# A change to a kernel

A Trainium2 kernel in raw Bass. Each change is traced through the code before it is run; then its result is given, and at the end why.

## The inputs

From the reference program:

~~~python
D_MODEL = 1024
BATCH = 1
SEQ = 256
DEPTH = 2
CHUNK = 64
N_A_LAYERS = DEPTH // 2
N_B_LAYERS = DEPTH - N_A_LAYERS
EPS = 1e-6
MA_HEADS = 8
MA_QK = 64
MA_V = D_MODEL // MA_HEADS
MA_CONV = 4
MA_QK_COLS = 2 * MA_HEADS * MA_QK
MA_PROJ = MA_QK_COLS + 2 * D_MODEL + 2 * MA_HEADS
SB_HEADS = 16
SB_DIM = D_MODEL // SB_HEADS
SB_BLOCK = 128
PEER_HEADS = 8
PEER_NKEYS = 128
PEER_EXPERTS = PEER_NKEYS * PEER_NKEYS
PEER_QDIM = 256
PEER_TOPK = 16
PEER_BLOCK = 128
N_EVEN = (DEPTH + 1) // 2
N_ODD = DEPTH // 2
DIFF_HEADS = 4
DIFF_QK_DIM = 64
DIFF_V_DIM = 2 * DIFF_QK_DIM
ATTN_Q_BLOCK = 128
MOBA_HEADS = 4
MOBA_HEAD_DIM = 128
MOBA_BLOCK = 256
MOBA_TOPK = 3
MOBA_Q_CHUNK = 64
DIFF_QK_W = DIFF_HEADS * 2 * DIFF_QK_DIM
DIFF_V_W = DIFF_HEADS * DIFF_V_DIM
MOBA_W = MOBA_HEADS * MOBA_HEAD_DIM
HY_IN_W = 2 * DIFF_QK_W + DIFF_V_W + 3 * MOBA_W
HY_MIX_W = DIFF_V_W + MOBA_W
GLA_HEADS = 4
GLA_K_W = D_MODEL // 2
GLA_V_W = D_MODEL
GLA_DK = GLA_K_W // GLA_HEADS
LN_EPS = 1e-5
def setup_inputs(seed=0):
    out = dict(first_inputs(seed))
    for name, value in second_inputs(seed + 1).items():
        if name != "x":
            out[name + "_2"] = value
    return out
def setup_inputs(seed=0):
    import zlib
    import numpy as np
    out = dict(_drawn_inputs(seed))
    spreads = {}
    factors = {'ada_b': 3.009,
     'norm_mix_g': 5.918,
     'norm_ffn_g': 4.028,
     'ma_hnorm_g': 7.322,
     'kv_ada_b': 8.0,
     'kv_norm_g': 7.892,
     'k_norm_g': 8.0,
     'sb_q_norm_g': 8.0,
     'diff_lambda_2': 2.998,
     'diff_subln_2': 30.19,
     'gla_b_gate_2': 8.0,
     'gla_norm_2': 26.594}
    for name, (base, spread) in spreads.items():
        noise = np.random.default_rng([zlib.crc32(name.encode()), seed]).standard_normal(out[name].shape)
        drawn = base * np.exp(spread * noise) if base else spread * noise
        out[name] = jnp.asarray(drawn.astype(out[name].dtype))
    for name, factor in factors.items():
        out[name] = (out[name] * factor).astype(out[name].dtype)
    return out
~~~

## The kernel

This version passes the check below. Parts that the changes do not touch are left out, as marked.

~~~python
import math
import numpy as np
import concourse.bass as bass
from concourse import mybir
from concourse.alu_op_type import AluOpType as ALU
from contextlib import ExitStack
D = 1024
T = 256
TB = T // 128
RING = 4
SPLITS = 4
EPS = 1e-6
# ... lines 13 to 24 left out
FIRST = {}
# ... lines 26 to 32 left out
ADA_ROWS = len(ADA_POS) // 8
TAIL = 3
SPLIT_TURNS = (0, 1, 2, 4, 5, 6, 7, 8)
NORMS = {"mix0": (0, 0, 1), "ffn0": (1, 3, 4), "kv": (2, 8, 9), "mix1": (3, 6, 7), "ffn1": (4, 11, 12)}
LN_TURNS = {6: 0, 7: 1, 8: 2}
# ... lines 38 to 57 left out
def build(nc, io, out):
# ... lines 59 to 66 left out
    with ctx:
# ... lines 68 to 76 left out
        hTsplit = sbuf("hT_split", [128, 2, 8, T], fp32r)
# ... lines 78 to 80 left out
        mods = sbuf("mods", [128, ADA_ROWS, 8])
        gains = sbuf("gains", [128, len(NORMS), 8])
        silu_row = sbuf("silu_c_row", [128, D])
        ln_cols = sbuf("ln_columns", [128, 2 * len(LN_TURNS), 8])
# ... lines 85 to 88 left out
        ps = ctx.enter_context(nc.psum_tensor("ps", [128, 8, 512], fp32))
# ... lines 90 to 93 left out
        normed_low = arena[:, 0:2 * D].rearrange("p (c t) -> p c t", t=T)
        normed_tok = arena[:, 3 * D:5 * D].rearrange("p (c t) -> p c t", t=T)
        HIGH, REST = 0, 1
# ... lines 97 to 119 left out
        after_dve = Chain(dve, "dve_step_done")
# ... lines 121 to 133 left out
        mod_ready = sem("mod_ready")
        scale_ready = sem("scale_ready")
# ... lines 136 to 150 left out
        turned = sem("turned")
        turned_out = sem("turned_out")
# ... lines 153 to 166 left out
        def passes(out_, stationary, moving, start, stop):
            order = ((HIGH, HIGH), (HIGH, REST), (REST, HIGH))
# ... lines 169 to 172 left out
        def wide_passes(bank, stationary, moving, start, stop):
            pe.matmul(ps[:, bank, :].rearrange("p (k t) -> p k t", k=2), stationary(HIGH), moving, start=start, stop=stop, skip_group_check=True)
            return pe.matmul(ps[:, bank, 0:T], stationary(REST), moving[:, HIGH, :], start=False, stop=stop, skip_group_check=True)
# ... lines 176 to 181 left out
        def high(n, i=0, step=1):
# ... lines 183 to 186 left out
            act.activation(wsplit[:, n % SPLITS, HIGH, :], ring[:, slot(POS[n]), :], ACT.Copy).then_inc(high_ready, 1)
# ... lines 188 to 190 left out
        def rest(eng, n, i=0, step=1):
            eng.wait_ge(high_ready, i * step + (n + 1))
            w = wsplit[:, n % SPLITS]
            eng.tensor_tensor(w[:, REST, :], ring[:, slot(POS[n]), :], w[:, HIGH, :].bitcast(fp32), ALU.subtract).then_inc(split_ready, 1)
# ... lines 195 to 205 left out
        def outs_before(turn):
            return sum(OUT_GROUPS[:turn])
# ... lines 208 to 218 left out
        def lin_rows(n0, bank, turn=None, tail=False, split=None, split0=0, between=None, bank_free=None, rows_of=lambda part, c: hTsplit[:, part, c, :]):
# ... lines 220 to 256 left out
        def lin_cols(n, dst, i=0, step=1, turn=None, moving=hTsplit):
            pe.wait_ge(split_ready, i * step + (n + 1))
            w = wsplit[:, n % SPLITS]
            for c in range(8):
                chunk_split(turn, c)
                mm = passes(dst, lambda part: w[:, part, c * 128:(c + 1) * 128], lambda part: moving[:, part, c, :], c == 0, c == 7)
            mm.then_inc(tiles_used, 1)
        def first_two_cols(n, dst, second, turn):
            w, w2 = wsplit[:, n % SPLITS], wsplit[:, (n + 1) % SPLITS]
            pe.wait_ge(split_ready, n + 1)
            for c in range(8):
                chunk_split(turn, c)
                at = slice(c * 128, (c + 1) * 128)
                mm = passes(dst, lambda part: w[:, part, at], lambda part: hTsplit[:, part, c, :], c == 0, c == 7)
# ... lines 271 to 274 left out
                for part in (HIGH, REST):
                    pe.matmul(second, w2[:, HIGH, at], hTsplit[:, part, c, :], start=c == 0 and part == HIGH, stop=False, skip_group_check=True)
            pe.wait_ge(split_ready, n + 2)
            for c in range(8):
                mm = pe.matmul(second, w2[:, REST, c * 128:(c + 1) * 128], hTsplit[:, HIGH, c, :], start=False, stop=c == 7, skip_group_check=True)
            mm.then_inc(tiles_used, 1)
        def first_two_wide(n, bank, bank2, turn):
            w, w2 = wsplit[:, n % SPLITS], wsplit[:, (n + 1) % SPLITS]
            pe.wait_ge(split_ready, n + 1)
            for c in range(8):
                chunk_split(turn, c)
                at = slice(c * 128, (c + 1) * 128)
                mm = wide_passes(bank, lambda part: w[:, part, at], hTsplit[:, :, c, :], c == 0, c == 7)
# ... lines 288 to 291 left out
                pe.matmul(ps[:, bank2, :].rearrange("p (k t) -> p k t", k=2), w2[:, HIGH, at], hTsplit[:, :, c, :], start=c == 0, stop=False, skip_group_check=True)
            pe.wait_ge(split_ready, n + 2)
            for c in range(8):
                mm = pe.matmul(ps[:, bank2, 0:T], w2[:, REST, c * 128:(c + 1) * 128], hTsplit[:, HIGH, c, :], start=False, stop=c == 7, skip_group_check=True)
# ... lines 296 to 298 left out
        def gate_w_act(src):
            act.activation(gate_w(HIGH), src, ACT.Copy).then_inc(gate_w_high, 1)
        def gate_w_dve(n, src):
            dve.wait_ge(gate_w_high, n + 1)
            dve.tensor_tensor(gate_w(REST), src, gate_w(HIGH).bitcast(fp32), ALU.subtract).then_inc(gate_w_ready, 1)
# ... lines 304 to 324 left out
        def turn_pe(n, src=tok):
            ahead, ahead_bank, behind, bank = HOLDS.get(n, (0,) * 4)
            hold_pe(ahead, ahead_bank)
            for k, (tb, c0, c1) in enumerate(((0, 0, 4), (0, 4, 8), (1, 0, 2), (1, 2, 4), (1, 4, 6), (1, 6, 8))):
# ... lines 329 to 331 left out
                if k == 0 and n >= 1:
                    pe.wait_ge(turned_out, outs_before(n))
                for c in range(c0, c1):
                    mm = pe.transpose(turned_chunk(c)[:, tb * 128:(tb + 1) * 128], src[:, tb, c * 128:(c + 1) * 128], ident[:])
                if tb:
                    mm.then_inc(turned, 1)
            hold_pe(behind, bank)
        def turned_group(c0, c1):
            b, at = 4 + c0 // 2, T * (c0 % 2)
            return ps[:, b, at:at + T * (c1 - c0)].rearrange("p (c t) -> p c t", t=T)
        def turned_chunk(c):
            return ps[:, 4 + c // 2, T * (c % 2):T * (c % 2) + T]
        def turn_act(n):
            for c0, c1 in CHUNK_GROUPS:
                act.wait_ge(turned, 4 * n + c0 // 2 + 1)
                act.activation(hTsplit[:, HIGH, c0:c1], turned_group(c0, c1), ACT.Copy).then_inc(turned_out, 1)
        def turn_rest_dve(n):
            for m, (c0, c1) in enumerate(CHUNK_GROUPS):
                high, low = (hTsplit[:, k, c0:c1] for k in (HIGH, REST))
                dve.wait_ge(turned_out, outs_before(n) + (2 if m < 2 else m + 1))
                dve.tensor_tensor(low, turned_group(c0, c1), high.bitcast(fp32), ALU.subtract).then_inc(x_split_ready, 1)
        def affine_turn_act(n, scale, bias, normed):
            for c in range(8):
                if c % 2 == 0:
                    act.wait_ge(turned, 4 * n + c // 2 + 1)
                step = act.activation(normed[:, c], turned_chunk(c), ACT.Identity, scale=scale[:, c:c + 1], bias=bias[:, c:c + 1])
                if c == 0 or c % 2:
                    step.then_inc(turned_out, 1)
        def modulated_turn_act(n, norm, scaled, normed=normed_low):
            k, shift, _ = NORMS[norm]
            act.wait_ge(scale_ready, scaled)
            affine_turn_act(n, gains[:, k], mods[:, shift], normed)
        def norm_turn_dve(n, normed):
            for m, (c0, c1) in enumerate(CHUNK_GROUPS):
                high, low = (hTsplit[:, k, c0:c1] for k in (HIGH, REST))
                dve.wait_ge(turned_out, outs_before(n) + m + 1)
                after_dve(dve.tensor_copy(high, normed[:, c0:c1]))
                dve.tensor_tensor(low, normed[:, c0:c1], high.bitcast(fp32), ALU.subtract).then_inc(x_split_ready, 1)
        ss = stat[:, 10:14]
        rms_eps, ln_eps, second_bias = stat[:, 81:82], stat[:, 82:83], stat[:, 83:84]
        std = stat[:, 4:6]
        rstd = stat[:, 6:8]
        def sqrt_table_act():
            act.activation(stat[:, 8:9], ident[:, 0:1], ACT.Sqrt)
        def squares_count(k):
            return 4 * k - 2 if k else 0
        def rms_act(k, n0=None):
            def square(tb, at, columns):
                act.activation(tok[:, tb, columns], x[:, tb, columns], ACT.Square, accum_out=ss[:, at:at + 1]).then_inc(squares_ready, 1)
            def root(tb, squares, at, bias):
                act.wait_ge(squares_ready, squares_count(k) + squares)
                act.activation(std[:, tb:tb + 1], ss[:, at:at + 1], ACT.Sqrt, scale=1.0 / D, bias=bias).then_inc(rms_std, 1)
            sqrt_table_act()
            if k == 0:
                act.wait_ge(ones_set, 3)
                square(0, 0, slice(0, D))
                square(1, 1, slice(0, D))
# ... lines 389 to 414 left out
        def residual_dve(k, gate_k, gate, done_tiles, n0, rms=None, bank=0, scale=1.0):
            def gated(tb, columns):
                y = ps[:, bank + 2 * tb:bank + 2 * tb + 2, :].rearrange("p a b -> p (a b)")
                after_dve(dve.scalar_tensor_tensor(out=tok[:, tb, columns], in0=y[:, columns], scalar=scale, in1=gate[:, columns], op0=ALU.mult, op1=ALU.mult))
# ... lines 419 to 447 left out
        def ln_act(k, n0=None, turn=None, normed=None, beside=None):
            def root(tb):
                act.wait_ge(ln_var, 2 * k + tb + 1)
                act.activation(std[:, tb:tb + 1], agg[:, tb, 1:2], ACT.Sqrt, bias=ln_eps).then_inc(ln_std, 1)
# ... lines 452 to 456 left out
            r = LN_TURNS[turn]
# ... lines 458 to 464 left out
            affine_turn_act(turn, ln_cols[:, 2 * r], ln_cols[:, 2 * r + 1], normed)
# ... lines 466 to 504 left out
        def affine_steps_dve(k, turn):
            def times(tb):
                if tb == 0:
                    dve.wait_ge(turned, 4 * turn + 4)
# ... lines 509 to 558 left out
        def ada_dve(a, products):
# ... lines 560 to 564 left out
            if c == 7:
                dve.wait_ge(ada_used, a + 1)
                dve.tensor_tensor(mods[:, row, :], mods[:, row, :], dots[:, row % 2], ALU.add).then_inc(mod_ready, 1)
# ... lines 568 to 572 left out
        def first_mod_out_dve(bank):
            dve.wait_ge(mod_summed, 1)
            dve.tensor_tensor(mods[:, 0, :], mods[:, 0, :], ps[:, bank, 0:8], ALU.add).then_inc(mod_ready, 1)
# ... lines 576 to 584 left out
        def scale_dve(norm):
            k, _, scale = NORMS[norm]
            dve.wait_ge(mod_ready, scale + 1)
            dve.scalar_tensor_tensor(out=gains[:, k, :], in0=mods[:, scale, :], scalar=1.0, in1=gains[:, k, :], op0=ALU.add,
                                     op1=ALU.mult).then_inc(scale_ready, 1)
        gate_rows = nc.dram_tensor("gate_rows", (3 * D,), fp32).ap()
        def gate_row_out_sp(k):
            row = GATE_ROW[k]
            sp.wait_ge(mod_ready, row + 1)
            sp.dma_start(gate_rows[(k - 1) * D:k * D].rearrange("(c p) -> p c", p=128), mods[:, row, :], allow_slow_non_contiguous=True).then_inc(gate_spread, 16)
# ... lines 595 to 606 left out
        def gate_spread_pe(k, bank):
            row = GATE_ROW[k]
            pe.wait_ge(mod_ready, row + 1)
            for c in range(8):
                mm = pe.matmul(ps[:, bank + c // 4, (c % 4) * 128:(c % 4 + 1) * 128], mods[:, row, c:c + 1].broadcast_to([128, 128]), ident[:],
# ... lines 612 to 624 left out
        def dense_pe(n0, n, jbefore, turn_n):
            def up(j, p, i, wait, turn=None):
# ... lines 627 to 630 left out
                for c in range(8):
                    chunk_split(turn, c)
                    if j == n - 1:
                        mm = passes(first_of(up_bank(j)), lambda part: w[:, part, c * 128:(c + 1) * 128], lambda part: hTsplit[:, part, c, :], c == 0, c == 7)
                    else:
                        mm = wide_passes(up_bank(j), lambda part: w[:, part, c * 128:(c + 1) * 128], hTsplit[:, :, c, :], c == 0, c == 7)
# ... lines 637 to 667 left out
        def dense_act(n0, n, jbefore, pbefore):
# ... lines 669 to 678 left out
            def hidden_top(j, i, wait):
# ... lines 680 to 682 left out
                act.activation(hidden[:, j % 3, HIGH, :], activated[:, j % 3, :], ACT.Copy).then_inc(hidden_high, 1)
# ... lines 684 to 704 left out
        def dense_dve(n0, n, jbefore, pbefore, beside):
# ... lines 706 to 715 left out
            def hidden_rest(j, i):
                dve.wait_ge(hidden_high, i * PAIRS + (jbefore + j + 1))
                dve.tensor_tensor(hidden[:, j % 3, REST, :], activated[:, j % 3, :], hidden[:, j % 3, HIGH, :].bitcast(fp32),
# ... lines 719 to 769 left out
        ml_sc, ml_arg_r, ml_e_r, ml_p_r, ml_pv, ml_den_d, ml_th_r, ml_sq_r, ml_ss, ml_t1_r, ml_var_r, ml_std_r, ml_r_r, ml_spread, ml_x_r, ml_xh, ml_out = (
# ... lines 771 to 774 left out
        ML_T = FIRST["mlstm"]
        ML_O = FIRST["mlstm_out"]
# ... lines 777 to 781 left out
        def mlstm_pool():
# ... lines 783 to 788 left out
            rests_pool(ML_T + 1, 3)
            pool.wait_ge(ml_gate_dve, M_READY)
            pool.dma_start(ml_rows.rearrange("(h t) -> h t", t=T), ml_M).then_inc(ml_M_moved, 16)
            for n in range(ML_T + 4, ML_T + 6):
# ... lines 793 to 795 left out
            for n in range(ML_T + 6, ML_T + 10):
                rest(pool, n)
        def mlstm_pe():
# ... lines 799 to 806 left out
            for c in range(8):
                chunk_split(0, c)
                at = GATE_COLS * (c % 4)
                mm = passes(ps[0:GATE_COLS, 2, 0:T], lambda part: ml_gate_w(part)[:, c // 4, at:at + GATE_COLS], lambda part: hTsplit[:, part, c, :],
                            c == 0, c == 7)
            mm.then_inc(ml_gates, 1)
            for c in range(8):
# ... lines 814 to 817 left out
                lin_cols(ML_T + c, ps[:, QK_BANK[c], 0:T])
# ... lines 819 to 835 left out
            lin_rows(ML_T + 8, 0, between=beside_v)
            pe.wait_ge(ml_cols_ready, 1)
            def values(h):
                pe.wait_ge(ml_p_r, h + 1)
                if h >= 2:
                    pe.wait_ge(ml_t1_r, h - 1)
                p, v, o, sums = ml_p[:, h % 2], ml_v[:, :, 128 * h:128 * h + 128], ps[:, h % 2, :], ps[0:8, 2 + h // 4, :]
                pe.matmul(o[:, 0:T], v[:, 0], p[:, 0:T], start=True, stop=False, skip_group_check=True)
                pe.matmul(o[:, 128:T], v[:, 1], p[:, T:384], start=False, stop=True, skip_group_check=True).then_inc(ml_pv, 1)
                pe.matmul(sums[:, 0:T], ml_pick[:, h, :], p[:, 0:T], start=h % 4 == 0, stop=False, skip_group_check=True)
                pe.matmul(sums[:, 128:T], ml_pick[:, h, :], p[:, T:384], start=False, stop=h % 4 == 3, skip_group_check=True).then_inc(ml_den_d, 1)
            def squares(h):
                pe.wait_ge(ml_sq_r, h + 1)
                pe.matmul(ps[0:8, 2 + h // 4, T:2 * T], ml_pick[:, h, :], ml_sq[:, h % 2], start=False, stop=h % 4 == 3,
                          skip_group_check=True).then_inc(ml_ss, 1)
            def spread(h):
                pe.wait_ge(ml_r_r, h // 4 + 1)
                if h in (2, 6):
                    pe.wait_ge(ml_x_r, h if h == 2 else 4)
                pe.matmul(ps[:, 3 if h in (4, 5) else 2, T * (h % 2):T * (h % 2) + T], ml_sel[:, h, :], ml_r[:, h // 4, :], start=True, stop=True).then_inc(ml_spread, 1)
            for h in range(8):
                if h >= 2:
                    pe.wait_ge(ml_th_r, h - 1)
                lin_cols(ML_T + 16 + h, ps[:, 6 + h % 2, 0:T])
                if h == 0:
                    pe.wait_ge(ml_v_r, 2)
                if h == 7:
                    spread(0)
                    spread(1)
                values(h)
                if h < 6:
                    scores(h + 2)
                if h:
                    squares(h - 1)
            spread(2)
            spread(3)
            squares(7)
            pe.wait_ge(ml_p_r, 8)
            pe.wait_ge(ml_th_r, 8)
            def beside_out(c):
                if c == 2:
                    pe.wait_ge(ml_t1_r, 8)
                    for h in range(4, 8):
                        spread(h)
                if c == 3:
                    gate_spread_pe(0, 0)
            lin_rows(ML_O, 4, None, True, split=ml_out, between=beside_out, rows_of=mlstm_out)
        def mlstm_out(part, c):
            return hidden[:, c, part, :] if c < 3 else hTsplit[:, part, c, :]
        def mlstm_act():
# ... lines 886 to 888 left out
            act.activation(ml_gate_w(HIGH), ml_gate_src(), ACT.Copy).then_inc(gate_w_high, 1)
            modulated_turn_act(0, "mix0", 1)
            highs_act(ML_T, 3)
            act.wait_ge(ml_gate_dve, F_ABS)
            act.activation(ml_lnf, ml_lnf, ACT.Exp, scale=-1.0).then_inc(ml_gate_act, 1)
            act.wait_ge(ml_gate_act, F_EXP)
            act.activation(ml_lnf, ml_lnf, ACT.Ln, bias=1.0).then_inc(ml_gate_act, 1)
            def tap(c):
                act.wait_ge(tiles_used, ML_T + c + 1)
                act.activation(ml_y[:, c % 2, :], ps[:, QK_BANK[c], 0:T], ACT.Copy, scale=ml_conv_w[:, c, 3:4]).then_inc(ml_tap, 1)
# ... lines 899 to 910 left out
            high(ML_T + 3)
            for c in range(8):
                if c < 7:
# ... lines 914 to 916 left out
                    high(ML_T + c + 4)
                silu(c)
            highs_act(ML_T + 11, 2)
# ... lines 920 to 922 left out
            def decay(h):
# ... lines 924 to 926 left out
                for at, src, lo, tb in ((0, ml_arg, 0, 0), (128, ml_Mb, 128, 0), (T, ml_arg, 128, 1)):
                    step = act.activation(ml_e[:, h % 2, at:at + 128], src[:, h, lo:lo + 128], ACT.Exp, scale=-1.0, bias=ml_cols[:, tb, h:h + 1])
                step.then_inc(ml_e_r, 1)
            def out_high(h):
                act.wait_ge(ml_x_r, h + 1)
                if h == 3:
                    act.wait_ge(tiles_used, ML_T + 24)
                act.activation(mlstm_out(HIGH, h), ml_x[:, h % 2], ACT.Copy).then_inc(ml_xh, 1)
# ... lines 935 to 941 left out
            highs_act(ML_T + 13, 2)
            act.wait_ge(ml_gate_dve, M_SUM)
            act.activation(ml_nm, ml_sum, ACT.Exp, scale=-1.0).then_inc(ml_gate_act, 1)
            decay(0)
            highs_act(ML_T + 15, 2)
            decay(1)
            act.wait_ge(tiles_used, ML_T + 16)
            for tb in range(TB):
                act.activation(ml_v[:, tb], ps[:, 2 * tb:2 * tb + 2, :].rearrange("p a b -> p (a b)"), ACT.Copy).then_inc(ml_v_r, 1)
            highs_act(ML_T + 17, 2)
            for h in range(8):
                act.wait_ge(tiles_used, ML_T + 16 + h + 1)
                if h >= 2:
                    act.wait_ge(ml_t1_r, h - 1)
                act.activation(ml_th[:, h % 2], ps[:, 6 + h % 2, 0:T], ACT.Tanh, scale=0.5).then_inc(ml_th_r, 1)
# ... lines 957 to 965 left out
                if h < 5:
                    high(ML_T + 19 + h)
# ... lines 968 to 971 left out
                elif h == 6:
                    high(ML_O)
                    high(ML_O + 1)
            high(ML_O + 2)
# ... lines 976 to 978 left out
            high(ML_O + 3)
            std(1)
            for h in range(4, 8):
                high(ML_O + h)
                out_high(h)
            gate_act(0, 0, ml_gate)
        def mlstm_dve():
            dve.wait_ge(silu_c_ready, 1)
            for a in range(16):
                if a == 8:
                    dve.wait_ge(silu_row_ready, 1)
                if a < 8:
                    ada_first_dve(a, ml_acc[:, 0])
                else:
                    ada_dve(a, ml_acc[:, 1])
                if a == 3:
                    rms_rstd_dve(0, 0)
                    rms_tok_dve(0, slice(0, D))
                elif a == 8:
                    rms_rstd_dve(0, 1)
                    rms_tok_dve(1, slice(0, 512))
                    rms_tok_dve(1, slice(512, D))
                elif a == 9:
                    dve.wait_ge(mods_in, 16 * 3)
                    dve.wait_ge(ml_par, 16 * 7)
                    dve.wait_ge(gate_w_high, 1)
                    dve.tensor_tensor(ml_gate_w(REST), ml_gate_src(), ml_gate_w(HIGH).bitcast(fp32), ALU.subtract).then_inc(gate_w_ready, 1)
                    first_mod_out_dve(0)
            scale_dve("mix0")
            norm_turn_dve(0, normed_low)
            rest(dve, ML_T)
            dve.wait_ge(ml_gates, 1)
            dve.wait_ge(ml_ones_set, 3)
            after_dve(dve.tensor_scalar(ml_i, ps[0:8, 2, 0:T], ml_bif[:, 0:1], None, ALU.add))
            after_dve(dve.tensor_scalar(ml_f, ps[FORGET_AT:GATE_COLS, 2, 0:T], ml_bif[:, 1:2], None, ALU.add))
            dve.scalar_tensor_tensor(out=ml_lnf, in0=ml_f, scalar=-1.0, in1=ml_f, op0=ALU.mult, op1=ALU.max).then_inc(ml_gate_dve, 1)
            after_dve(dve.tensor_scalar(ml_hnorm, ml_hnorm, 0.5, None, ALU.mult))
            dve.wait_ge(ml_gate_act, F_LN)
            after_dve(dve.scalar_tensor_tensor(out=ml_f, in0=ml_f, scalar=0.0, in1=ml_lnf, op0=ALU.min, op1=ALU.subtract))
            after_dve(dve.tensor_tensor_scan(ml_F, ml_one, ml_f, 0.0, ALU.mult, ALU.add))
            after_dve(dve.tensor_tensor(ml_u, ml_i, ml_F, ALU.subtract))
            dve.tensor_tensor_scan(ml_M, ml_zero, ml_u, 0.0, ALU.add, ALU.max).then_inc(ml_gate_dve, 1)
            dve.wait_ge(ml_gate_dve, M_READY)
            dve.tensor_tensor(ml_sum, ml_F, ml_M, ALU.add).then_inc(ml_gate_dve, 1)
            for c in range(8):
                dve.wait_ge(ml_tap, c + 1)
                y, raw = ml_y[:, c % 2, :], ps[:, QK_BANK[c], 0:T]
                for tap in range(1, 4):
                    last = dve.scalar_tensor_tensor(out=y[:, tap:T], in0=raw[:, 0:T - tap], scalar=ml_conv_w[:, c, 3 - tap:4 - tap],
                                                    in1=y[:, tap:T], op0=ALU.mult, op1=ALU.add)
# ... lines 1029 to 1032 left out
            splits_until(dve, ML_T + 10)
            rest(dve, ML_T + 10)
# ... lines 1035 to 1044 left out
            def gated(h):
                dve.wait_ge(ml_sq_r, h + 1)
                dve.wait_ge(ml_th_r, h + 1)
# ... lines 1048 to 1064 left out
                dve.scalar_tensor_tensor(out=ml_x[:, h % 2], in0=ml_t1[:, h], scalar=ml_hnorm[:, h:h + 1], in1=b, op0=ALU.mult, op1=ALU.mult).then_inc(ml_x_r, 1)
            def out_rest(h):
                dve.wait_ge(ml_xh, h + 1)
                dve.tensor_tensor(mlstm_out(REST, h), ml_x[:, h % 2], mlstm_out(HIGH, h).bitcast(fp32), ALU.subtract).then_inc(ml_out, 1)
            def two_out(h):
                out(h)
                out(h + 1)
                out_rest(h)
                out_rest(h + 1)
            ada_dve(18, ml_acc[:, 1])
            for c in range(3, 8):
                rest(dve, ML_T + 8 + c)
                ada_dve(16 + c, ml_acc[:, 1])
            weigh(0)
            rest(dve, ML_T + 16)
            for a in (24, 25):
                ada_dve(a, ml_acc[:, 1])
            rest(dve, ML_T + 17)
            for h in range(8):
                if h < 6:
                    for a in (26 + 2 * h, 27 + 2 * h):
                        ada_dve(a, ml_acc[:, 1])
                if h < 7:
                    weigh(h + 1)
                if h == 5:
                    variance(0)
                if h == 6:
                    gated(6)
                    ada_dve(38, ml_acc[:, 1])
                    rest(dve, ML_O)
                    two_out(0)
                else:
                    rest(dve, ML_T + 18 + h)
                    gated(h)
                if h == 5:
                    rstd(0)
            two_out(2)
            rest(dve, ML_O + 2)
            variance(1)
            rest(dve, ML_O + 3)
            rstd(1)
            rest(dve, ML_O + 4)
            two_out(4)
            ada_dve(39, ml_acc[:, 1])
            rest(dve, ML_O + 5)
            two_out(6)
            rest(dve, ML_O + 6)
            scale_dve("ffn0")
            rest(dve, ML_O + 7)
            residual_dve(0, 0, ml_gate, ML_O + 8, FIRST["peer0q"], 1, bank=4)
        pr = Place(start=EARLY * T, end=ROUTE)
        pr_sk, pr_iota32 = pr(2, 128), pr(128)
        pr_q, pr_s, pr_s2 = pr(2, T), pr(2, TB, 128), pr(TB, 128)
# ... lines 1118 to 1174 left out
        def peer_pe(l, turn):
# ... lines 1176 to 1188 left out
            for s in range(2, 16):
                pe.wait_ge(pr_q_out, 16 * l + s - 1)
                lin_cols(tq + s, ps[:, s % 2, 0:T])
                score(s - 1)
            def up(j):
# ... lines 1194 to 1197 left out
                if wide(j):
                    pe.wait_ge(split_ready, tu + j + 1)
                    w = wsplit[:, (tu + j) % SPLITS]
                    for c in range(8):
                        mm = wide_passes(4 + j % 3, lambda part: w[:, part, c * 128:(c + 1) * 128], hTsplit[:, :, c, :], c == 0, c == 7)
                    mm.then_inc(tiles_used, 1)
                else:
                    lin_cols(tu + j, ps[:, 4 + j % 3, 0:T])
# ... lines 1206 to 1259 left out
        def peer_act(l, turn, norm, scaled):
            tq, tu, td = FIRST[f"peer{l}q"], FIRST[f"up{l}"], FIRST[f"down{l}"]
            rms_act(2 * l + 1, tq)
            modulated_turn_act(turn, norm, scaled)
# ... lines 1264 to 1277 left out
            def next_high(j):
                if not added(j + 3):
                    high(tu + j + 3)
                if added(j + 4):
# ... lines 1282 to 1284 left out
                    act.activation(wsplit[:, n % SPLITS, REST, :], ring[:, slot(POS[n]), :], ACT.Copy, scale=-1.0).then_inc(negated, 1)
# ... lines 1286 to 1307 left out
            def hidden_top(j, i=0):
                if not (isinstance(i, int) and j < 3):
                    act.wait_ge(tiles_used, i * BODY + (td + j - 2))
                act.activation(hidden[:, j % 3, HIGH, :], acts(j, i), ACT.Copy).then_inc(hidden_high, 1)
# ... lines 1312 to 1330 left out
                    exps()
                if j == HEAD + 3:
                    act.wait_ge(pr_cols_t, l + 1)
                    for n in range(2):
                        src = ps[:, 2, T * n:T * n + T].rearrange("p (q a) -> p q a", a=STEP).unsqueeze(3).broadcast_to([128, STEPS, STEP, 2])
                        act.activation(pr_places[:, :, n], src, ACT.Copy).then_inc(pr_cols_out, 1)
            hidden_first(2)
            act.wait_ge(pr_weighted, weighted_count(l, 127))
            looped = 3 * l
            for j in range(3, 3 + (5 - looped) * BODY):
                high(td + j)
                hidden_top(j)
            if looped:
                with act.Fori(5 - looped, 5) as i:
                    for k in range(BODY):
                        high(td + 3 + k, i, BODY)
                        hidden_top(3 + k, i)
            for j in range(3 + 5 * BODY, 128):
                high(td + j)
                hidden_top(j)
        def peer_dve(l, turn):
            tq, tu, td = FIRST[f"peer{l}q"], FIRST[f"up{l}"], FIRST[f"down{l}"]
            norm_turn_dve(turn, normed_low)
            rests_dve(tq)
            dve.wait_ge(pr_par, 32 * (l + 1))
            def both(f):
                after_dve(*[f(tb) for tb in range(TB)])
            def top16(src, spare, val, idx):
                both(lambda tb: dve.max(val(tb)[:, 0:8], src(tb)))
                both(lambda tb: dve.max_index(idx(tb)[:, 0:8], val(tb)[:, 0:8], src(tb)))
                both(lambda tb: dve.match_replace(spare(tb), val(tb)[:, 0:8], src(tb), -3.0e38))
                both(lambda tb: dve.max(val(tb)[:, 8:16], spare(tb)))
                both(lambda tb: dve.max_index(idx(tb)[:, 8:16], val(tb)[:, 8:16], spare(tb)))
            for s in range(16):
                dve.wait_ge(pr_s_out, 16 * l + s + 1)
                top16(lambda tb: pr_s[:, s % 2, tb], lambda tb: pr_s2[:, tb], lambda tb: pr_val[:, tb, s], lambda tb: pr_idx[:, tb, s])
                dve.memset(stat[:, 253:254], 0.0).then_inc(pr_topped, 1)
            after_dve(dve.tensor_copy(pr_iota, pr_iota32), dve.tensor_copy(pr_idxf, pr_idx))
            for tb in range(TB):
                v = pr_val[:, tb].rearrange("p (h a) k -> p h a k", a=2)
                for a0, na, nb, at in BLOCKS:
                    last = dve.tensor_tensor(pr_cand[:, tb, :, at:at + na * nb].rearrange("p h (a b) -> p h a b", b=nb),
                                             v[:, :, 0, a0:a0 + na].unsqueeze(3).broadcast_to([128, 8, na, nb]),
# ... lines 1374 to 1450 left out
            def weighted_onehots(q):
                dve.wait_ge(pr_places_r, STEPS * l + q + 1)
                step = dve.tensor_tensor(step_weights_in[:, q % 2].rearrange("p k a (j d) -> p k a j d", d=2),
# ... lines 1454 to 1456 left out
            def down_rest(j, i=0):
# ... lines 1458 to 1462 left out
                dve.tensor_tensor(hidden[:, j % 3, REST, :], acts(j, i), hidden[:, j % 3, HIGH, :].bitcast(fp32), ALU.subtract).then_inc(hidden_ready, 1)
# ... lines 1464 to 1500 left out
            if l == 0:
                for later in ("kv", "mix1", "ffn1"):
                    scale_dve(later)
            residual_dve(2 * l + 1, 3 if l else 1, edge_b, td + 128, HY_T if l else SB_T, None if l else 2, scale=1.0 / PICK_SCALE)
# ... lines 1505 to 1531 left out
        def sb_pe():
# ... lines 1533 to 1546 left out
            for c in range(8):
# ... lines 1548 to 1552 left out
                elif c >= 2:
                    lin_cols(SB_T + c, ps[:, c % 2, 0:T])
# ... lines 1555 to 1559 left out
            for c in range(8):
# ... lines 1561 to 1564 left out
                lin_cols(FIRST["sb_q"] + c, ps[:, c % 2, 0:T], moving=q_input)
# ... lines 1566 to 1625 left out
        def sb_act():
            rms_act(2, SB_T)
            modulated_turn_act(2, "kv", 3)
# ... lines 1629 to 1636 left out
            def k_std(c):
# ... lines 1638 to 1640 left out
                act.activation(k_root(c), ps[:, 2 + c % 2, 0:T], ACT.Sqrt, bias=sb_gg[:, 1:2]).then_inc(sb_std_r, 1)
            def q_in_place(n, v):
                k, shift, _ = NORMS["mix1"]
                return act.activation(v, v, ACT.Identity, scale=gains[:, k, n:n + 1], bias=mods[:, shift, n:n + 1])
            sqrt_table_act()
            act.wait_ge(sb_gg_r, 1)
            for c in range(8):
# ... lines 1648 to 1651 left out
                if c == 0:
                    act.wait_ge(scale_ready, 4)
                    act.wait_ge(turned, 4 * 3 + 2)
                    for n in range(4):
                        step = q_in_place(n, turned_chunk(n))
                        if n % 2:
                            step.then_inc(turned_out, 1)
                elif c == 1:
                    act.wait_ge(turned, 4 * 3 + 4)
                    for n in range(4, 8):
                        step = q_in_place(n, turned_chunk(n))
                        if n % 2:
                            step.then_inc(turned_out, 1)
# ... lines 1665 to 1675 left out
            def rests(h):
# ... lines 1677 to 1679 left out
                for tb in range(TB):
                    lo, hi = (0, 128) if tb == 0 else (128, 384)
                    step = act.activation(sb_f[:, h % 2, lo + tb:hi + tb], ps[:, 3 - h % 2, lo:hi], ACT.Sigmoid, scale=sb_rq[:, 1, 16 * tb + h:16 * tb + h + 1])
# ... lines 1683 to 1688 left out
            def out_high(c):
                act.wait_ge(sb_pv, 2 * c + 2)
                act.activation(hTsplit[:, HIGH, c, :], ps[:, 4 + c % 2, 0:T], ACT.Copy).then_inc(sb_oh, 1)
# ... lines 1692 to 1700 left out
            rests(1)
            more_high()
            for h in range(4):
                turned_out_(h)
                rests(h + 2)
                more_high()
            act.wait_ge(tiles_used, FIRST["sb_v"] + 8)
            for odd in range(2):
                step = act.activation(sb_v[:, 0, :, odd, 64 * odd:64 * odd + 64], v_rows(0, odd), ACT.Copy)
            step.then_inc(sb_v_r, 1)
            for h in range(4, 16):
                turned_out_(h)
                if h < 14:
                    rests(h + 2)
                if h >= 6 and h % 2 == 0:
                    out_high(h // 2 - 3)
            for c in range(5, 8):
                out_high(c)
            highs_act(FIRST["sb_out"] + 3, 5)
        def sb_dve():
            norm_turn_dve(2, normed_low)
            rests_dve(SB_T)
            dve.wait_ge(sb_par, 16 * 3)
            after_dve(dve.scalar_tensor_tensor(out=sb_gg[:, 0:1], in0=sb_g[:, 0:1], scalar=-8.0, in1=sb_g[:, 1:2], op0=ALU.mult, op1=ALU.mult))
            dve.memset(sb_gg[:, 1:2], 64 * EPS).then_inc(sb_gg_r, 1)
            def q_split(high, low, src):
                after_dve(dve.tensor_copy(high, src))
                dve.tensor_tensor(low, src, high.bitcast(fp32), ALU.subtract).then_inc(sb_hq, 1)
            for m in range(4):
                dve.wait_ge(turned_out, outs_before(3) + m + 1)
                q_split(q_input[:, HIGH, 2 * m:2 * m + 2], q_input[:, REST, 2 * m:2 * m + 2], turned_group(2 * m, 2 * m + 2))
            for c in range(8):
                dve.wait_ge(sb_std_r, c + 1)
                r = k_root(c)
                after_dve(dve.reciprocal(r, r))
                dve.wait_ge(sb_raw, c + 1)
                for odd in range(2):
                    p = slice(64 * odd, 64 * odd + 64)
                    step = dve.scalar_tensor_tensor(out=sb_keys[p, 2 * c + odd, :], in0=sb_kT[p, c, :], scalar=sb_gg[p, 0:1], in1=r[p], op0=ALU.mult, op1=ALU.mult)
                step.then_inc(sb_k_r, 1)
            by_pair = sb_keys.rearrange("p (c h) t -> p c h t", h=2)
# ... lines 1742 to 1757 left out
            def out_rest(c):
                dve.wait_ge(sb_oh, c + 1)
                dve.tensor_tensor(hTsplit[:, REST, c, :], ps[:, 4 + c % 2, 0:T], hTsplit[:, HIGH, c, :].bitcast(fp32), ALU.subtract).then_inc(sb_or, 1)
# ... lines 1761 to 1811 left out
        def hy_pe():
            turn_pe(5, x)
            def tile(u, a):
                if u:
                    pe.wait_ge(hy_raw, 2 * u + a - 1)
                lin_cols(hy_tile(u) + a, ps[:, channel_bank(u, a), 0:T], turn=None if u or a else 5)
# ... lines 1818 to 1924 left out
        def hy_act():
# ... lines 1926 to 1935 left out
            def soft(u):
                kind, h, n = UNITS[u]
                scale = 64 ** -0.5 if kind == "d" else 128 ** -0.5
                for m in range(n):
# ... lines 1940 to 1943 left out
                    for tb in range(TB):
                        lo, hi = (0, 128) if tb == 0 else (128, 384)
                        act.activation(hy_p[:, b, lo:hi], hy_s[:, b, lo:hi], ACT.Exp, scale=scale, bias=hy_nm[:, b, 2 + tb:3 + tb],
# ... lines 1947 to 1961 left out
            def out_high(u, src):
                if OUT_AT[u] == 3:
                    act.wait_ge(tiles_used, HY_O)
                act.activation(mlstm_out(HIGH, OUT_AT[u]), src, ACT.Copy).then_inc(ml_xh, 1)
# ... lines 1966 to 2010 left out
            ln_act(0, FIRST["mlp0"], 6, normed_tok)
        def hy_dve():
# ... lines 2013 to 2042 left out
            def maxima(u):
                kind, h, n = UNITS[u]
                scale = 64 ** -0.5 if kind == "d" else 128 ** -0.5
                for m in range(n):
# ... lines 2047 to 2052 left out
                    dve.tensor_scalar(hy_nm[:, b, 2:4], hy_nm[:, b, 0:2], -scale, None, ALU.mult).then_inc(hy_nm_r, 1)
# ... lines 2054 to 2072 left out
            def out_rest(u, src):
                i = OUT_AT[u]
                dve.wait_ge(ml_xh, 8 + i + 1)
                dve.tensor_tensor(mlstm_out(REST, i), src, mlstm_out(HIGH, i).bitcast(fp32), ALU.subtract).then_inc(ml_out, 1)
# ... lines 2077 to 2139 left out
            scaled(3)
            out_rest(6, hy_o[:, 3])
            layer_norm_dve(0, HY_T + 32, FIRST["mlp0"], bank=4)
        def ln_pool(k, dst):
            if k:
                pool.wait_ge(x_affine, k)
            else:
                pool.wait_ge(x_ready, 4)
            for r, name in enumerate(("ln_mix_g", "ln_mix_b") if k % 2 == 0 else ("ln_ffn_g", "ln_ffn_b")):
                pool.dma_start(dst[:, r, :], io[name][k // 2, :].partition_broadcast(128)).then_inc(rows_in, 16)
        def mlp_pe(n, turn):
            turn_pe(turn, x)
            dense_pe(FIRST[f"mlp{n}"], 32, 256 + 32 * n, turn)
        def mlp_act(n, turn):
            dense_act(FIRST[f"mlp{n}"], 32, 256 + 32 * n, 32 * n)
            if n:
                ln_act(3)
            else:
                ln_act(1, GL_T, 7, gl_normed, gla_gate_act)
        def mlp_dve(n, turn):
            norm_turn_dve(turn, normed_tok)
            rests_dve(FIRST[f"mlp{n}"])
            times, plus = affine_steps_dve(2 * n, turn)
            dense_dve(FIRST[f"mlp{n}"], 32, 256 + 32 * n, 32 * n,
                      (None, None, lambda: times(0), lambda: plus(0), lambda: times(1), lambda: plus(1)))
            if n:
                last_norm_dve(3, FIRST["mlp1"] + 64)
            else:
                layer_norm_dve(1, FIRST["mlp0"] + 64, GL_T)
        gl = Place(2 * D, EDGE)
        gl_wl, gl_wu, gl_bg = gl(8, 16), gl(512, parts=16), gl(4)
        gl_mask, gl_norm = gl(GLA_LEVELS, 128), gl(2)
        gl_low = gl(T, parts=16)
        gl_q, gl_k, gl_b, gl_one = gl(4, T), gl(4, T), gl(4, T), gl(T)
        gl_qd, gl_kd = gl(GLA_LEVELS, 4 * T), gl(GLA_LEVELS - 1, 4 * T)
        gl_v = gl(TB, D)
        gl_normed = gl_v.rearrange("p a n -> p (a n)").rearrange("p (c t) -> p c t", t=T)
        gl_r = gl(8, T)
        gl_g, gl_l = gl(4, T), gl(4, T)
        gl_m = gl(GLA_LEVELS * T)
        gl_p = gl(2, 4, 128)
# ... lines 2181 to 2206 left out
        def gla_pe():
            turn_pe(7, x)
            def gates(c):
                if c == 0:
# ... lines 2211 to 2213 left out
                    for k in range(8):
                        chunk_split(7, k)
                        mm = passes(ps[0:16, 4, 0:T], lambda part: gate_w(part)[:, k, :], lambda part: hTsplit[:, part, k, :], k == 0, k == 7)
# ... lines 2217 to 2224 left out
            for c in range(12):
                if c >= 2:
                    pe.wait_ge(gl_cols, c - 1)
                lin_cols(GL_C + c, ps[:, 4 + c % 2, 0:T])
            def r_tile(k):
# ... lines 2230 to 2233 left out
                lin_cols(GL_R + k, ps[:, 7, 0:T])
# ... lines 2235 to 2319 left out
        def gla_act():
# ... lines 2321 to 2327 left out
            after_act(act.activation(gl_l, gl_l, ACT.Exp, scale=-1.0))
            act.activation(gl_l, gl_l, ACT.Ln, bias=1.0).then_inc(gl_ln, 1)
            highs_act(GL_T + 6, 2)
            def decay(lvl):
                act.wait_ge(gl_dec, lvl + 1)
                if lvl < GLA_LEVELS - 1:
                    first = gla_halves(lvl, gl_kd[:, lvl])[0]
                    act.activation(first, first, ACT.Exp, scale=1.0 / 16)
                second = gla_halves(lvl, gl_qd[:, lvl])[1]
                act.activation(second, second, ACT.Exp, scale=1.0 / 16).then_inc(gl_e, 1)
            def col_out(c):
                act.wait_ge(tiles_used, GL_C + c + 1)
                if c < 4:
                    dst, scale = gl_r[:, c], 1.0
                elif c % 2 == 0:
                    dst, scale = gl_q[:, (c - 4) // 2], 128 ** -0.5
                else:
                    dst, scale = gl_k[:, (c - 4) // 2], 1.0
                act.activation(dst, ps[:, 4 + c % 2, 0:T], ACT.Copy, scale=scale).then_inc(gl_cols, 1)
# ... lines 2347 to 2375 left out
            def out_high(h):
                act.wait_ge(ml_x_r, 12 + h + 1)
                for c in (2 * h, 2 * h + 1):
                    if c == 3:
                        act.wait_ge(tiles_used, GL_O)
                    act.activation(mlstm_out(HIGH, c), gl_r[:, c], ACT.Copy).then_inc(ml_xh, 1)
# ... lines 2382 to 2390 left out
            sqrt_table_act()
            root(0, 2)
            high(GL_O + 3)
            out_high(0)
            off(3)
            out_high(1)
            square(2)
            high(GL_O + 4)
            root(2, 1)
            square(3)
            out_high(2)
            high(GL_O + 5)
            root(3, 1)
            high(GL_O + 6)
            out_high(3)
            high(GL_O + 7)
            ln_act(2, FIRST["mlp1"], 8, normed_tok)
        def gla_dve():
            dve.wait_ge(gl_par, 16 * 5)
            gate_w_dve(1, gl_wl)
            norm_turn_dve(7, gl_normed)
            rests_dve(GL_T)
            rest(dve, GL_T + 3)
            dve.wait_ge(gl_zeroed, 2 * GLA_LEVELS)
            g, l = gla_flat(gl_g), gla_flat(gl_l)
            for h in range(4):
                dve.wait_ge(gl_gd, h // 2 + 1)
                last = dve.tensor_scalar(gl_g[:, h], ps[:, 6 + h // 2, T * (h % 2):T * (h % 2) + T], gl_bg[:, h:h + 1], None, ALU.add)
            after_dve(last)
            dve.scalar_tensor_tensor(out=l, in0=g, scalar=-1.0, in1=g, op0=ALU.mult, op1=ALU.max).then_inc(gl_abs, 1)
            rest(dve, GL_T + 4)
            rest(dve, GL_T + 5)
            dve.wait_ge(gl_ln, 1)
            after_dve(dve.scalar_tensor_tensor(out=g, in0=g, scalar=0.0, in1=l, op0=ALU.min, op1=ALU.subtract))
            for h in range(4):
                last = dve.tensor_tensor_scan(gl_b[:, h], gl_one, gl_g[:, h], 0.0, ALU.mult, ALU.add)
            after_dve(last)
            def differences(lvl):
                b1, b2 = gla_halves(lvl, gla_flat(gl_b))
                m = 128 >> lvl
                edge = b1[:, :, m - 1:m].broadcast_to(list(b1.shape))
# ... lines 2432 to 2522 left out
            def out_rest(h):
                for c in (2 * h, 2 * h + 1):
                    dve.wait_ge(ml_xh, 16 + c + 1)
                    dve.tensor_tensor(mlstm_out(REST, c), gl_r[:, c], mlstm_out(HIGH, c).bitcast(fp32), ALU.subtract).then_inc(ml_out, 1)
# ... lines 2527 to 2602 left out
        def _(eng):
# ... lines 2604 to 2607 left out
            eng.dma_start(mods[:], io["mods"]).then_inc(mods_in, 16)
            eng.dma_start(gains[:], io["gains"]).then_inc(mods_in, 16)
            eng.dma_start(ln_cols[:], io["ln_columns"]).then_inc(mods_in, 16)
# ... lines 2611 to 2633 left out
            mlp_pe(1, 8)
        @block.scalar
        def _(eng):
            eng.wait_ge(c_in, 16)
            eng.activation(silu_c, c_col, ACT.Silu).then_inc(silu_c_ready, 1)
            eng.wait_ge(x_in, 16)
            eng.wait_ge(consts_in, 16)
            mlstm_act()
            peer_act(0, 1, "ffn0", 2)
            sb_act()
            peer_act(1, 4, "ffn1", 5)
            hy_act()
            mlp_act(0, 6)
            gla_act()
            mlp_act(1, 8)
        @block.vector
        def _(eng):
            eng.wait_ge(consts_in, 16)
            eng.wait_ge(x_in, 16)
            mlstm_dve()
            peer_dve(0, 1)
            sb_dve()
            peer_dve(1, 4)
            hy_dve()
            mlp_dve(0, 6)
            gla_dve()
            mlp_dve(1, 8)
def row_tiles(w):
    n = w.shape[1] // D
    return w.reshape(8, 128, n, D).transpose(2, 0, 1, 3).reshape(-1, 128, D)
def col_tiles(w):
    n = w.shape[1] // 128
    return w.reshape(8, 128, n, 128).transpose(2, 1, 0, 3).reshape(-1, 128, D)
def dense_tiles(up, down):
    n = up.shape[0]
    tiles = np.empty((2 * n, 128, D), up.dtype)
    tiles[0:2] = up[0:2]
    tiles[2:2 * n - 2:2] = up[2:]
    tiles[3:2 * n - 2:2] = down[:n - 2]
    tiles[2 * n - 2:] = down[n - 2:]
    return tiles
def up_tiles(u):
    return u.reshape(128, 128, 8, 128).transpose(1, 3, 2, 0).reshape(128, 128, D)
# ... lines 2677 to 2710 left out
def lay_out(a):
# ... lines 2712 to 2734 left out
    io = {
        "stream": stream,
        "mods": columns([*bias0, *bias1[:2], *a["kv_ada_b"].reshape(2, D), *bias1[2:]]),
        "ln_columns": columns([a[f"ln_{kind}_{part}_2"][n] for kind, n in (("mix", 0), ("ffn", 0), ("mix", 1)) for part in "gb"]),
        "gains": columns([a["norm_mix_g"][0], a["norm_ffn_g"][0], a["kv_norm_g"], a["norm_mix_g"][1], a["norm_ffn_g"][1]]),
# ... lines 2740 to 2763 left out
~~~

## The check

Each version is built for the chip and then run in the instruction-level simulator with its race detector on. The run must end, and the outputs must be finite and agree with the reference within bounds. A version can fail by a data race, a semaphore race, a deadlock, NaN or inf, wrong values, a read of memory that it has not written, or a refusal by the build. The simulator fills memory that was never written with NaN and refuses most reads of bytes that still belong to an earlier tile. The race detector takes semaphore waits and drains, with what follows from them, as order. Queue order serves between TensorE's matmuls and transposes, except in the row-tile case below; on another engine it does not order a compute instruction's write after an earlier compute instruction's read, whatever the distance. It also counts as data races, when nothing orders them, two engines on one PSUM bank and 32-partition quadrant, reads included; two matmuls from different row tiles of one tiling mode into one bank and quadrant; and two Pool instructions in which different Q7 cores both read or both write the same 16 partitions, the cores being counted from each operand's start partition. A wait on an engine's compute instruction covers its earlier compute instructions. Most reads of SBUF or PSUM bytes last written under another tensor's name are refused, padding included.

## Change 1, to the kernel above

~~~diff
--- before.py
+++ after.py
@@ -361,11 +361,16 @@
             k, shift, _ = NORMS[norm]
             act.wait_ge(scale_ready, scaled)
             affine_turn_act(n, gains[:, k], mods[:, shift], normed)
-        def norm_turn_dve(n, normed):
+        def norm_turn_dve(n, normed, scale, bias):
             for m, (c0, c1) in enumerate(CHUNK_GROUPS):
                 high, low = (hTsplit[:, k, c0:c1] for k in (HIGH, REST))
-                dve.wait_ge(turned_out, outs_before(n) + m + 1)
-                after_dve(dve.tensor_copy(high, normed[:, c0:c1]))
+                if m == 0:
+                    dve.wait_ge(turned, 4 * n + 1)
+                    after_dve(dve.tensor_scalar(hTsplit[:, HIGH, 0], turned_chunk(0), scale[:, 0:1], bias[:, 0:1], ALU.mult, ALU.add))
+                    dve.wait_ge(turned_out, outs_before(n) + 1)
+                else:
+                    dve.wait_ge(turned_out, outs_before(n) + m + 1)
+                    after_dve(dve.tensor_copy(high, normed[:, c0:c1]))
                 dve.tensor_tensor(low, normed[:, c0:c1], high.bitcast(fp32), ALU.subtract).then_inc(x_split_ready, 1)
         ss = stat[:, 10:14]
         rms_eps, ln_eps, second_bias = stat[:, 81:82], stat[:, 82:83], stat[:, 83:84]
@@ -1005,7 +1010,7 @@
                     dve.tensor_tensor(ml_gate_w(REST), ml_gate_src(), ml_gate_w(HIGH).bitcast(fp32), ALU.subtract).then_inc(gate_w_ready, 1)
                     first_mod_out_dve(0)
             scale_dve("mix0")
-            norm_turn_dve(0, normed_low)
+            norm_turn_dve(0, normed_low, gains[:, 0], mods[:, 0])
             rest(dve, ML_T)
             dve.wait_ge(ml_gates, 1)
             dve.wait_ge(ml_ones_set, 3)
@@ -1348,9 +1353,9 @@
             for j in range(3 + 5 * BODY, 128):
                 high(td + j)
                 hidden_top(j)
-        def peer_dve(l, turn):
+        def peer_dve(l, turn, norm):
             tq, tu, td = FIRST[f"peer{l}q"], FIRST[f"up{l}"], FIRST[f"down{l}"]
-            norm_turn_dve(turn, normed_low)
+            norm_turn_dve(turn, normed_low, gains[:, NORMS[norm][0]], mods[:, NORMS[norm][1]])
             rests_dve(tq)
             dve.wait_ge(pr_par, 32 * (l + 1))
             def both(f):
@@ -1718,7 +1723,7 @@
                 out_high(c)
             highs_act(FIRST["sb_out"] + 3, 5)
         def sb_dve():
-            norm_turn_dve(2, normed_low)
+            norm_turn_dve(2, normed_low, gains[:, NORMS["kv"][0]], mods[:, NORMS["kv"][1]])
             rests_dve(SB_T)
             dve.wait_ge(sb_par, 16 * 3)
             after_dve(dve.scalar_tensor_tensor(out=sb_gg[:, 0:1], in0=sb_g[:, 0:1], scalar=-8.0, in1=sb_g[:, 1:2], op0=ALU.mult, op1=ALU.mult))
@@ -2157,7 +2162,7 @@
             else:
                 ln_act(1, GL_T, 7, gl_normed, gla_gate_act)
         def mlp_dve(n, turn):
-            norm_turn_dve(turn, normed_tok)
+            norm_turn_dve(turn, normed_tok, ln_cols[:, 2 * LN_TURNS[turn]], ln_cols[:, 2 * LN_TURNS[turn] + 1])
             rests_dve(FIRST[f"mlp{n}"])
             times, plus = affine_steps_dve(2 * n, turn)
             dense_dve(FIRST[f"mlp{n}"], 32, 256 + 32 * n, 32 * n,
@@ -2408,7 +2413,7 @@
         def gla_dve():
             dve.wait_ge(gl_par, 16 * 5)
             gate_w_dve(1, gl_wl)
-            norm_turn_dve(7, gl_normed)
+            norm_turn_dve(7, gl_normed, ln_cols[:, 2 * LN_TURNS[7]], ln_cols[:, 2 * LN_TURNS[7] + 1])
             rests_dve(GL_T)
             rest(dve, GL_T + 3)
             dve.wait_ge(gl_zeroed, 2 * GLA_LEVELS)
@@ -2651,9 +2656,9 @@
             eng.wait_ge(consts_in, 16)
             eng.wait_ge(x_in, 16)
             mlstm_dve()
-            peer_dve(0, 1)
+            peer_dve(0, 1, 'ffn0')
             sb_dve()
-            peer_dve(1, 4)
+            peer_dve(1, 4, 'ffn1')
             hy_dve()
             mlp_dve(0, 6)
             gla_dve()
~~~

### Trace

1. The diff, hunk by hunk.
 - `norm_turn_dve` takes `scale, bias`. For m = 0 it waits `turned >= 4n+1`. It then runs a `tensor_scalar` from `turned_chunk(0)` (PSUM) into `hTsplit[:, HIGH, 0]`, with `scale[:, 0:1]` and `bias[:, 0:1]` as pointer scalars, and after that waits `turned_out >= outs_before(n)+1`. For m > 0 nothing changes.
 - `mlstm_dve` passes `gains[:, 0]`, `mods[:, 0]`.
 - `peer_dve` gains `norm` and passes that norm's gain and shift rows.
 - `sb_dve` passes the "kv" rows.
 - `mlp_dve` passes two `ln_cols` rows.
 - `gla_dve` passes the `ln_cols` rows of turn 7.
 - The vector block passes 'ffn0' and 'ffn1' to `peer_dve`.
 No allocation is added and no semaphore increment is added or removed.

2. Groups and counts. The `CHUNK_GROUPS` line is left out, but `affine_turn_act` increments `turned_out` where `c == 0 or c % 2`, that is at c = 0, 1, 3, 5, 7, five times. DVE waits `outs_before(n) + m + 1`. Five groups (0,1), (1,2), (2,4), (4,6), (6,8) fit both this and `turn_rest_dve`, where m = 0 and m = 1 share the wait for 2. So is group 0 exactly chunk 0? On that reading it is, and the single-chunk `tensor_scalar` fills all of `high` for m = 0. The following `low = normed - high` still waits for ACT's first increment. The counts for m = 0 are then 1 on `turned_out`, and the last trip, m = 4, waits 5, as before.

3. Operand legality. `tensor_scalar` on VectorE reads one PSUM tensor and two [128,1] fp32 scalars and writes SBUF fp32r. Other DVE instructions also read a PSUM tensor with a [128,1] scalar, such as `dve.tensor_scalar(gl_g[:, h], ps[...], gl_bg[:, h:h + 1], None, ALU.add)`. One PSUM tensor input is allowed, and both pointer scalars have one dtype. Nothing here is refused.

4. Values. ACT computes `Identity(scale * in + bias)` from the same PSUM data with `gains[:, k]` and `mods[:, shift]`; the DVE form multiplies and then adds. A last-bit difference between the two is taken up by `low`, because low is `normed - high`. Are the rows the same? For turn 0, NORMS["mix0"] = (0, 0, 1), so gains row 0 and mods row 0 match. "kv" gives row 2 and shift 8. LN_TURNS[7] = 1 gives `ln_cols` rows 2 and 3, as in `ln_act`. The values agree.

5. Is the PSUM chunk complete at `turned >= 4n+1`? In `turn_pe`, the steps k = 0 and 1 are (0,0,4) and (0,4,8) with tb = 0 and no increment; k = 2 is (1,0,2), whose last transpose increments `turned`. At n = 0 the value 1 means both token halves of chunks 0 and 1 have been written. MATMULs complete in program order, so this data is present. Later transposes go to chunks 2 to 7, in banks 5, 6 and 7. TensorE therefore leaves bank 4 alone at that moment.

6. Who else is on bank 4 then? `turned_chunk(0)` is `ps[:, 4, 0:256]`, and `turned_chunk(1)` is `ps[:, 4, 256:512]`: the same bank, all four quadrants. In `affine_turn_act`, c = 0 does `act.wait_ge(turned, 4 * n + c // 2 + 1)`, which is `turned >= 4n+1`, and then an activation reading `turned_chunk(0)`. c = 1 reads `turned_chunk(1)` with no further wait. So at n = 0, once `turned` is 1, ACT reads bank 4 twice and DVE's new `tensor_scalar` reads bank 4 as well.

7. Is there a line that orders the two reads? Before its `tensor_scalar`, DVE has only the `turned` wait; its wait on ACT's `turned_out` comes after that instruction. On the ACT side, `modulated_turn_act` waits `scale_ready >= 1`, which DVE raises in `scale_dve("mix0")`, before the `tensor_scalar` and not after it. ACT waits for nothing that follows the DVE read. Before the change, the DVE turn read only `normed` and its own `high`, both in SBUF, so DVE did not touch this bank during ACT's pass. The Trainium skill's PSUM page says that any two engines on one bank and 32-partition quadrant at once collide, reads against reads included, and that the hardware does not arbitrate. The check counts reads too. The pair is unordered on every schedule.

8. Do later turns differ? For n = 1 (`peer_dve(0, 1, 'ffn0')`), DVE waits `turned >= 5`, and ACT's c = 0 waits `turned >= 5` after `scale_ready >= 2`. This is the same open pair. n = 2 waits 9 on both sides, n = 4 waits 17, and turns 6, 7 and 8 go through `ln_act` to `affine_turn_act` in the same way. The lines of `ln_act` before the affine call are partly left out, but the call itself carries the same wait.

9. A second question at n = 0: what orders the scalar read of `gains[:, 0]` after its write? `scale_dve("mix0")` writes `gains[:, 0, :]` on DVE with `.then_inc(scale_ready, 1)`, and the next DVE instruction is the new one, with no `scale_ready` wait. `turned` comes from transposes of `tok`, and no printed line makes those depend on `scale_ready`. The Trainium skill's VectorE page warns that a same-engine read after a write is not safe without a semaphore: a [P,1] result used as the next instruction's scalar operand was read stale. So this is another unordered pair, though the omitted lines of `turn_pe` could hold waits. `mods[:, 0]` is covered: `scale_dve` waits `mod_ready >= 2`, which the row 0 increment belongs to.

10. The write to `hTsplit[:, HIGH, 0]`: earlier PE readers precede the transposes in TensorE order, and `turned` follows them. The next instruction, the subtract that reads `high`, is fenced by `after_dve`. The `ln_cols` DMA was waited for with `dve.wait_ge(mods_in, 16 * 3)`. These places close.

11. Weighing. No wait count is made unreachable, so a hang is not indicated, and the arithmetic is sound. The bank 4 pair of step 7 is open from the first turn on every schedule. The scalar pair of step 9 is of the same class and close to it in time. The forecast is a data race, first met in turn 0, between DVE's `tensor_scalar` on `turned_chunk(0)` and either ACT's reads of bank 4 or the unfenced `gains` write.

Verdict before the run: it fails with a data race (chance of passing: 3 in 100).

### Result

The version failed with a data race.

~~~text
RaceCondition: Single-core race (core 0)
READ(gains) without proper synchronization with prior op WRITE(gains) which is DVE instruction #33, but this READ is only synchronized with DVE instructions through #32.
Prior Instruction I-23339 : DVE TensorScalarPtr wait:S[mod_ready]>=2 out=[dt.float32@gains_set:[[40, 128], [1, 8]]] in=[dt.float32@mods_set+8:[[112, 128], [1, 8]], 1, dt.float32@gains_set:[[40, 128], [1, 8]]] op0=AluOpType.add reverse0=False op1=AluOpType.mult reverse1=False apply_transpose=False is_tensor_scalar_addr=False is_scalar_tensor_tensor=True is_tensor_tensor_scan=False negate_second_output=False  update:S[scale_ready]++1
Current Instruction I-23341 : DVE TensorScalarPtr wait:S[turned]>=1 out=[dt.float32r@hT_split_set:[[4096, 128], [1, 256]]] in=[dt.float32@ps_set+2048:[[4096, 128], [1, 256]], dt.float32@gains_set:[[40, 128], [1, 1]], dt.float32@mods_set:[[112, 128], [1, 1]]] op0=AluOpType.mult reverse0=False op1=AluOpType.add reverse1=False apply_transpose=False is_tensor_scalar_addr=False is_scalar_tensor_tensor=False is_tensor_tensor_scan=False negate_second_output=False  update:S[dve_step_done]++1
~~~

## Why change 1 failed

Another version passed the same check. Against the failing version (the hunks that bear on the fault; 8 others are left out):

~~~diff
--- before.py
+++ after.py
@@ -361,16 +361,11 @@
             k, shift, _ = NORMS[norm]
             act.wait_ge(scale_ready, scaled)
             affine_turn_act(n, gains[:, k], mods[:, shift], normed)
-        def norm_turn_dve(n, normed, scale, bias):
+        def norm_turn_dve(n, normed):
             for m, (c0, c1) in enumerate(CHUNK_GROUPS):
                 high, low = (hTsplit[:, k, c0:c1] for k in (HIGH, REST))
-                if m == 0:
-                    dve.wait_ge(turned, 4 * n + 1)
-                    after_dve(dve.tensor_scalar(hTsplit[:, HIGH, 0], turned_chunk(0), scale[:, 0:1], bias[:, 0:1], ALU.mult, ALU.add))
-                    dve.wait_ge(turned_out, outs_before(n) + 1)
-                else:
-                    dve.wait_ge(turned_out, outs_before(n) + m + 1)
-                    after_dve(dve.tensor_copy(high, normed[:, c0:c1]))
+                dve.wait_ge(turned_out, outs_before(n) + m + 1)
+                after_dve(dve.tensor_copy(high, normed[:, c0:c1]))
                 dve.tensor_tensor(low, normed[:, c0:c1], high.bitcast(fp32), ALU.subtract).then_inc(x_split_ready, 1)
         ss = stat[:, 10:14]
         rms_eps, ln_eps, second_bias = stat[:, 81:82], stat[:, 82:83], stat[:, 83:84]
@@ -1010,7 +1006,7 @@
                     dve.tensor_tensor(ml_gate_w(REST), ml_gate_src(), ml_gate_w(HIGH).bitcast(fp32), ALU.subtract).then_inc(gate_w_ready, 1)
                     first_mod_out_dve(0)
             scale_dve("mix0")
-            norm_turn_dve(0, normed_low, gains[:, 0], mods[:, 0])
+            norm_turn_dve(0, normed_low)
             rest(dve, ML_T)
             dve.wait_ge(ml_gates, 1)
             dve.wait_ge(ml_ones_set, 3)
~~~

The message names two DVE instructions. I-23339 is the `scale_dve("mix0")` instruction: it writes `gains[:, 0, :]` and increments `scale_ready`. I-23341 is the new `dve.tensor_scalar(hTsplit[:, HIGH, 0], turned_chunk(0), scale[:, 0:1], bias[:, 0:1], ...)`, whose scalar operand is `gains[:, 0:1]` of row 0. Before it DVE waits only `turned >= 1`, a count raised by TensorE's transposes. No wait before the read covers DVE instruction #33; the read is ordered only through #32.

The deciding rule is in the message and on the Trainium skill's VectorE page: queue order on that engine does not make a read after a write safe. In the passing kernel DVE writes these gains, but ACT reads them, after `act.wait_ge(scale_ready, scaled)`; DVE's turn reads no gains, only `normed` and its own `high`.

The repair deletes the early `tensor_scalar` and restores `after_dve(dve.tensor_copy(high, normed[:, c0:c1]))`. That removes the read itself, so it cures the race, and it also removes DVE's read of PSUM bank 4 beside ACT's.

A chip may be exposed too: that page measured a [P,1] result used as the next instruction's scalar operand read stale in every trial. The printed code does not settle whether the wait on `turned` gives the write time to land. The unordered DVE and ACT reads of bank 4 can collide on the chip if they overlap; not run.

The trace in hindsight. Step 9 decided it: it names the `gains[:, 0]` write, the missing `scale_ready` wait and the stale scalar read, which is exactly the reported pair.

Step 11 ranked the bank 4 reads of step 7 level with or before it; the message names the `gains` pair. The bank 4 pair stays a sound second fault by the code, unreported, and the passing version lacks it.

Step 8 is right for turns 1, 2 and 4; for turns 6, 7 and 8 it is unproved, not refuted, since, as it says itself, lines of `ln_act` are left out.

Step 2's groups are a reading from counts; the message's output of 256 elements is the one chunk that the new line names and does not show the groups. Step 9's doubt about omitted waits in `turn_pe` is settled: none ordered the read.

To carry over. When a VectorE instruction takes over work from another engine, check that each per-partition scalar it reads is covered by a semaphore wait or an explicit drain even if VectorE itself wrote it just before, and that the other engine is not reading the same PSUM bank and quadrant with nothing to order the two reads.
